# A change to a kernel

A Trainium2 kernel in Tile. Each change is traced through the code before it is run; then its result is given, and at the end why.

## The inputs

From the reference program:

~~~python
D_MODEL = 1024
BATCH = 1
SEQ = 2048
DEPTH = 1
D_MIX = D_MODEL
HEAD_DIM = 64
W_A = D_MIX // 4
W_B = D_MIX // 4
W_C = D_MIX - W_A - W_B
N_HEADS_A = W_A // HEAD_DIM
N_Q_HEADS = W_C // HEAD_DIM
GQA_GROUP = 4
N_KV_HEADS = N_Q_HEADS // GQA_GROUP
KV_W = N_KV_HEADS * HEAD_DIM
CHUNK = 128
CONV_WIDTH = 31
CONV_PAD = CONV_WIDTH // 2
WINDOW = 128
BLOCK = 128
N_BUCKETS = 32
MAX_DISTANCE = 128
LN_EPS = 1e-5
NEG_INF = -1e30
DEEPNORM_ALPHA = (2 * DEPTH) ** 0.25
DEEPNORM_BETA = (8 * DEPTH) ** -0.25
SPLITS = (W_A, W_A, W_A,
          W_B, W_B, W_B,
          W_C, KV_W, KV_W, W_C)
D_IN = 3 * W_A + 3 * W_B + 2 * W_C + 2 * KV_W
ATTN_WIDTH = 3 * D_MODEL // 4
N_ATTN_HEADS = ATTN_WIDTH // HEAD_DIM
CONV_WIDTH_2 = D_MODEL - ATTN_WIDTH
MIX_WIDTH = ATTN_WIDTH + CONV_WIDTH_2
IN_WIDTH = 4 * ATTN_WIDTH + 4 * CONV_WIDTH_2
CONV_K = 3
DILATED_PATTERNS = ((128, 1), (512, 4), (2048, 16))
ROPE_THETA = 10000.0
NORM_EPS = 1e-6
_drawn_inputs = setup_inputs
def setup_inputs(seed=0):
    out = dict(first_inputs(seed))
    for name, value in second_inputs(seed + 1).items():
        if name != "x":
            out[name + "_2"] = value
    return out
def setup_inputs(seed=0):
    import zlib
    import numpy as np
    out = dict(_drawn_inputs(seed))
    spreads = {}
    factors = {'gmlp_ln_g': 7.308,
     'gmlp_ln_b': 8.0,
     'b_spatial': 3.601,
     'conv_b': 8.0,
     'conv_ln_g': 6.17,
     'conv_ln_b': 8.0,
     'attn_sink': 64.0,
     'rel_bias': 3.238,
     'norm_pre_g_2': 3.735,
     'norm_post_g_2': 46.444}
    for name, (base, spread) in spreads.items():
        noise = np.random.default_rng([zlib.crc32(name.encode()), seed]).standard_normal(out[name].shape)
        drawn = base * np.exp(spread * noise) if base else spread * noise
        out[name] = __import__('jax').numpy.asarray(drawn.astype(out[name].dtype))
    for name, factor in factors.items():
        out[name] = (out[name] * factor).astype(out[name].dtype)
    return out
~~~

## The kernel

This version passes the check below.

~~~python
import itertools
import math
from contextlib import ExitStack
import numpy as np
import concourse.bass as bass
import concourse.tile as tile
from concourse import mybir
from concourse._compat import with_exitstack
from concourse.masks import make_identity
F = mybir.dt.float32
R = mybir.dt.float32r
AF = mybir.ActivationFunctionType
OP = mybir.AluOpType
AX = mybir.AxisListType
S = 2048
D = 1024
NEG = -1e30
ALPHA = 2.0 ** 0.25
GELU_C = math.sqrt(2.0 / math.pi)
@with_exitstack
def tile_hybrid(
    ctx: ExitStack,
    tc: tile.TileContext,
    x, ln_in_g, ln_in_b, w_in, gmlp_ln_g, gmlp_ln_b, w_spatial, b_spatial, conv_w, conv_b,
    conv_ln_g, conv_ln_b, attn_sink, rel_bias, w_out, post_ln_g, post_ln_b, norm_pre_g_2,
    w_in_2, conv_w_2, w_out_2, norm_post_g_2,
    c_cos, c_sin, c_hot, c_mask1, c_mask23, c_same,
    out,
):
    nc = tc.nc
    x = x[0]
    out = out[0]
    w_in = w_in[0]
    w_out = w_out[0]
    P = ctx.enter_context(tc.tile_pool(name="sb", bufs=1))
    dram = ctx.enter_context(tc.tile_pool(name="dram", bufs=1, space=bass.MemoryType.DRAM))
    psum = ctx.enter_context(tc.tile_pool(name="psum", bufs=1, space=bass.MemoryType.PSUM))
    BANKS = {"A": 3, "B": 2, "C": 2, "D": 1}
    def bank(tag):
        return psum.tile([128, 512], F, tag=tag, name="ps" + tag, bufs=BANKS[tag])
    def big(name, ty=F):
        return P.tile([128, 4096], ty, tag="big", name=name, bufs=10)
    def t2(name, ty=F):
        return P.tile([128, 512], ty, tag="t2", name=name, bufs=7)
    def wt(tag, ty, bufs):
        return P.tile([128, 8, 128], ty, tag=tag, name=tag, bufs=bufs)
    def small(name, shape, bufs=1):
        return P.tile(shape, F, tag=name, name=name, bufs=bufs)
    def dma(dst, src):
        nc.sync.dma_start(dst, src)
    def col(ap, n, name):
        t = small(name, [128, n])
        dma(t, ap.rearrange("(e p) -> p e", p=128))
        return t
    def row(dst, ap):
        n = dst.shape[-1]
        dma(dst, bass.AP(tensor=ap.tensor, offset=ap.offset, ap=[[0, dst.shape[0]], [1, n]]))
    def sub_lo(eng, dst, src, hi):
        eng.tensor_tensor(dst, src, hi.bitcast(F), op=OP.subtract)
    def copy(dst, src, **kw):
        nc.scalar.activation(dst, src, AF.Copy, **kw)
    def transpose4(pt, src):
        for t in range(4):
            nc.tensor.transpose(pt[:, t * 128:t * 128 + 128], src(t), ident)
    ident = small("ident", [128, 128])
    make_identity(nc, ident)
    mhalf = small("mhalf", [128, 4])
    nc.vector.memset(mhalf, -0.5)
    def rsqrt(dst, v, tmp):
        n = v.shape[1]
        nc.gpsimd.tensor_tensor(dst, v, mhalf[:, :n], op=OP.pow)
        nc.vector.tensor_tensor(tmp, dst, dst, op=OP.mult)
        nc.vector.scalar_tensor_tensor(tmp, tmp, -0.5, v, op0=OP.mult, op1=OP.mult)
        nc.vector.scalar_tensor_tensor(dst, tmp, 1.5, dst, op0=OP.add, op1=OP.mult)
    def dt(name, shape):
        return dram.tile(shape, F, name=name)
    d_qhi, d_qlo = dt("d_qhi", [512, S]), dt("d_qlo", [512, S])
    d_khi, d_klo = dt("d_khi", [128, S]), dt("d_klo", [128, S])
    d_v1 = dt("d_v1", [16, 128, 256])
    d_gu = dt("d_gu", [256, S])
    d_sp, d_yb, d_bg = dt("d_sp", [256, S]), dt("d_yb", [256, S]), dt("d_bg", [256, S])
    d_cg = dt("d_cg", [512, S])
    d_x1 = dt("d_x1", [S, D])
    d_q2hi, d_q2lo = dt("d_q2hi", [768, S]), dt("d_q2lo", [768, S])
    d_k2hi, d_k2lo = dt("d_k2hi", [768, S]), dt("d_k2lo", [768, S])
    d_v2, d_v2f = dt("d_v2", [S, 12, 128]), dt("d_v2f", [S, 12, 64])
    d_g2, d_cv2, d_o2 = dt("d_g2", [768, S]), dt("d_cv2", [256, S]), dt("d_o2", [768, S])
    d_bias = dt("d_bias", [128, 4096])
    rstd_s = small("rstd_s", [128, 16])
    nmr_s = small("nmr_s", [128, 16])
    def split_weights(ap):
        raw, hi, lo = wt("wraw", F, 1), wt("whi", R, 3), wt("wlo", R, 3)
        dma(raw, ap.rearrange("(k p) c -> p k c", p=128))
        copy(hi, raw)
        sub_lo(nc.gpsimd, lo, raw, hi)
        return hi, lo
    def group(w, cols, rhs, by_chunk=False):
        n = len(cols)
        if by_chunk:
            wps = [split_weights(w[:, c0:c0 + 128]) for c0 in cols]
        for i in range(4 * n):
            c, e = divmod(i, n) if by_chunk else (i % 4, i // 4)
            if not by_chunk and c == 0:
                wp = split_weights(w[:, cols[e]:cols[e] + 128])
            hi, lo = wps[e] if by_chunk else wp
            xh, xl = rhs[c]
            ps = bank("A")
            for k in range(8):
                nc.tensor.matmul(ps, hi[:, k], xh[:, k], start=k == 0, stop=False)
                nc.tensor.matmul(ps, hi[:, k], xl[:, k], start=False, stop=False)
                nc.tensor.matmul(ps, lo[:, k], xh[:, k], start=False, stop=k == 7)
            yield c, e, slice(c * 512, c * 512 + 512), ps
    def silu2(dst, ps):
        t = t2("t")
        nc.scalar.activation(t, ps, AF.Tanh, scale=0.5)
        nc.vector.scalar_tensor_tensor(dst if dst is not None else t, t, 1.0, ps, op0=OP.add, op1=OP.mult)
        return t
    def gelu2(dst, ps):
        u = t2("u")
        nc.scalar.activation(u, ps, AF.Square)
        nc.vector.tensor_scalar(u, u, 0.044715, 1.0, op0=OP.mult, op1=OP.add)
        nc.vector.tensor_tensor(u, u, ps, op=OP.mult)
        nc.scalar.activation(u, u, AF.Tanh, scale=GELU_C)
        nc.vector.scalar_tensor_tensor(dst, u, 1.0, ps, op0=OP.add, op1=OP.mult)
    def token_norm(tag, chunk, eps, btag):
        st, mv = small(tag + "st", [128, 4, 6], 2), small(tag + "mv", [128, 4, 2], 2)
        ve, tmp, rs = small(tag + "ve", [128, 4], 2), small(tag + "vt", [128, 4], 2), small(tag + "rs", [128, 4], 2)
        pts = []
        for hf in range(2):
            pt = bank(btag)
            for t in range(2):
                for e in range(2):
                    tt = hf * 2 + t
                    nc.tensor.transpose(pt[:, t * 256 + e * 128:t * 256 + e * 128 + 128], chunk[:, e, tt * 128:tt * 128 + 128], ident)
            for t in range(2):
                nc.vector.bn_stats(st[:, hf * 2 + t], pt[:, t * 256:t * 256 + 256])
                nc.vector.bn_aggr(mv[:, hf * 2 + t], st[:, hf * 2 + t])
            pts.append(pt)
        nc.vector.tensor_scalar(ve, mv[:, :, 1], eps, None, op0=OP.add)
        rsqrt(rs, ve, tmp)
        def normed(dst, t):
            nc.vector.tensor_scalar(dst, pts[t // 2][:, (t % 2) * 256:(t % 2) * 256 + 256], mv[:, t, 0:1], rs[:, t:t + 1], op0=OP.subtract, op1=OP.mult)
        return normed
    XT, XC = [], []
    def load_x(c):
        xc = big("xc").rearrange("p (t d) -> p t d", t=4)
        for t in range(4):
            dma(xc[:, t], x[c * 512 + t * 128:c * 512 + t * 128 + 128])
        XC.append(xc)
    load_x(0)
    g_in, b_in = col(ln_in_g, 8, "g_in"), col(ln_in_b, 8, "b_in")
    load_x(1)
    first = group(w_in, (1280, 1408, 2304), XT, True)
    def first_gates():
        for _ in range(3):
            c, e, cs, ps = next(first)
            t = silu2(None, ps)
            dma(d_bg[e * 128:e * 128 + 128, cs] if e < 2 else d_cg[0:128, cs], t)
    for c in range(4):
        xc = XC[c]
        st, mv = small("xst", [128, 4, 2, 6], 2), small("xmv", [128, 4, 2], 2)
        ve, tmp = small("xve", [128, 4], 2), small("xvt", [128, 4], 2)
        cs = slice(c * 4, c * 4 + 4)
        for t in range(4):
            for hf in range(2):
                nc.vector.bn_stats(st[:, t, hf], xc[:, t, hf * 512:hf * 512 + 512])
            nc.vector.bn_aggr(mv[:, t], st[:, t].rearrange("p a b -> p (a b)"))
        nc.vector.tensor_scalar(ve, mv[:, :, 1], 1e-5, None, op0=OP.add)
        rsqrt(rstd_s[:, cs], ve, tmp)
        nc.vector.scalar_tensor_tensor(nmr_s[:, cs], mv[:, :, 0], -1.0, rstd_s[:, cs], op0=OP.mult, op1=OP.mult)
        for t in range(4):
            i = c * 4 + t
            if t % 2:
                nc.vector.tensor_scalar(xc[:, t], xc[:, t], mv[:, t, 0:1], rstd_s[:, i:i + 1], op0=OP.subtract, op1=OP.mult)
            else:
                nc.scalar.activation(xc[:, t], xc[:, t], AF.Identity, bias=nmr_s[:, i:i + 1], scale=rstd_s[:, i:i + 1])
        xh, xl = (big(q, R).rearrange("p (k t) -> p k t", k=8) for q in ("xh", "xl"))
        for d in range(8):
            pt = bank("B")
            transpose4(pt, lambda t: xc[:, t, d * 128:d * 128 + 128])
            u = t2("u")
            nc.vector.tensor_scalar(u, pt, g_in[:, d:d + 1], b_in[:, d:d + 1], op0=OP.mult, op1=OP.add)
            nc.scalar.activation(xh[:, d], pt, AF.Identity, bias=b_in[:, d:d + 1], scale=g_in[:, d:d + 1])
            sub_lo(nc.gpsimd, xl[:, d], u, xh[:, d])
        XT.append((xh, xl))
        if c < 2:
            load_x(c + 2)
        if c:
            first_gates()
    first_gates()
    def glu(e, cs, ps):
        t = t2("t")
        nc.scalar.activation(t, ps, AF.Tanh, scale=0.5)
        nc.vector.scalar_tensor_tensor(y2[:, e, cs], t, 1.0, y2[:, e, cs], op0=OP.add, op1=OP.mult)
    y2 = big("y2").rearrange("p (e t) -> p e t", e=2)
    for c, e, cs, ps in group(w_in, (768, 1024, 896, 1152), XT):
        if e % 2 == 0:
            copy(y2[:, e // 2, cs], ps)
        else:
            glu(e // 2, cs, ps)
    sc = big("scr")
    acc = sc[:, 0:1024].rearrange("p (e t) -> p e t", e=2)
    yn = sc[:, 0:1024].rearrange("p (t c) -> p t c", t=4)
    gvs = [sc[:, 1024 + q * 1024:2048 + q * 1024] for q in range(2)]
    ws = sc[:, 3072:3584]
    bs = sc[:, 3584:3840].rearrange("p (a t) -> p a t", a=2)
    cw_raw = sc[0:31, 3840:4096]
    cwt = small("cwt", [128, 2, 31])
    dma(cw_raw, conv_w[0])
    pt = bank("C")
    for e in range(2):
        nc.tensor.transpose(pt[:, e * 32:e * 32 + 31], cw_raw[:, e * 128:e * 128 + 128], ident[:31, :31])
    nc.vector.tensor_scalar(cwt, pt[:, 0:64].rearrange("p (e k) -> p e k", e=2)[:, :, 0:31], 0.5, None, op0=OP.mult)
    cb, clg, clb = col(conv_b[0], 2, "cb"), col(conv_ln_g[0], 2, "clg"), col(conv_ln_b[0], 2, "clb")
    clg2, clb2 = small("clg2", [128, 2]), small("clb2", [128, 2])
    nc.vector.tensor_scalar(clg2, clg, 0.5, None, op0=OP.mult)
    nc.vector.tensor_scalar(clb2, clb, 0.5, None, op0=OP.mult)
    def conv_steps():
        for c in range(4):
            cs = slice(c * 512, c * 512 + 512)
            for e in range(2):
                nc.vector.tensor_scalar(acc[:, e], y2[:, e, cs], cwt[:, e, 15:16], cb[:, e:e + 1], op0=OP.mult, op1=OP.add)
                for k in range(31):
                    if k == 15:
                        continue
                    a = max(0, 15 - k - c * 512)
                    z = min(512, S + 15 - k - c * 512)
                    o = c * 512 + k - 15
                    if k % 3 == 0:
                        yield
                    nc.vector.scalar_tensor_tensor(acc[:, e, a:z], y2[:, e, o + a:o + z], cwt[:, e, k:k + 1], acc[:, e, a:z], op0=OP.mult, op1=OP.add)
            yield
            normed = token_norm("c", acc, 1e-5, "C")
            yield
            for t in range(4):
                normed(yn[:, t], t)
            for e in range(2):
                pt = bank("C")
                transpose4(pt, lambda t: yn[:, t, e * 128:e * 128 + 128])
                es = slice(e * 128, e * 128 + 128)
                cth, cu, bgt = t2("cth"), t2("cu"), t2("bgt")
                dma(bgt, d_bg[es, cs])
                nc.scalar.activation(cth, pt, AF.Tanh, bias=clb2[:, e:e + 1], scale=clg2[:, e:e + 1])
                nc.vector.tensor_scalar(cu, pt, clg[:, e:e + 1], clb[:, e:e + 1], op0=OP.mult, op1=OP.add)
                nc.vector.scalar_tensor_tensor(cu, cth, 1.0, cu, op0=OP.add, op1=OP.mult)
                nc.gpsimd.tensor_tensor(cu, cu, bgt, op=OP.mult)
                dma(d_yb[es, cs], cu)
                yield
    conv = conv_steps()
    def behind(units, each=1):
        for u in units:
            yield u
            for _ in range(each):
                next(conv, None)
    for q in range(2):
        for c, e, cs, ps in behind(group(w_in, (q * 128, 512 + q * 128), XT, True), 2):
            if e == 0:
                gu = t2("gu")
                gelu2(gu, ps)
            else:
                t = silu2(None, ps)
                nc.vector.tensor_tensor(gu, gu, t, op=OP.mult)
                dma(d_gu[q * 128:q * 128 + 128, cs], gu)
    glg, glb = col(gmlp_ln_g[0], 2, "glg"), col(gmlp_ln_b[0], 2, "glb")
    for h in range(4):
        row(bs[(h % 2) * 64:(h % 2) * 64 + 64, h // 2], b_spatial[0, h])
    wsr = t2("wsr").rearrange("p (h j) -> p h j", h=4)
    dma(wsr, w_spatial[0].rearrange("h i j -> i h j"))
    pt = bank("B")
    transpose4(pt, lambda h: wsr[:, h])
    copy(ws, pt)
    ones = t2("ones")[:, 0:64]
    nc.vector.memset(ones, 1.0)
    pt = bank("D")
    for h in range(4):
        nc.tensor.matmul(pt[(h % 2) * 64:(h % 2) * 64 + 64, h // 2 * 128:h // 2 * 128 + 128], ones, ws[:, h * 128:h * 128 + 128], start=True, stop=True)
    for q in range(2):
        nc.vector.scalar_tensor_tensor(bs[:, q], pt[:, q * 128:q * 128 + 128], glb[:, q:q + 1], bs[:, q], op0=OP.mult, op1=OP.add)
    def put_q(rows, cs, ps):
        hi, lo = t2("qh", R), t2("ql", R)
        copy(hi, ps, scale=0.125)
        nc.vector.scalar_tensor_tensor(lo, ps, 0.125, hi.bitcast(F), op0=OP.mult, op1=OP.subtract)
        dma(d_qhi[rows, cs], hi.bitcast(F))
        dma(d_qlo[rows, cs], lo.bitcast(F))
    for c, e, cs, ps in behind(group(w_in, (256, 384, 1536), XT, True)):
        gv = gvs[c % 2].rearrange("p (e t) -> p e t", e=2)
        if e == 2:
            put_q(slice(0, 128), cs, ps)
            continue
        gelu2(gv[:, e], ps)
        if e == 0:
            continue
        normed = token_norm("g", gv, 4e-5, "B")
        vn = gvs[c % 2].rearrange("p (t c) -> p t c", t=4)
        for t in range(4):
            normed(vn[:, t], t)
        for q in range(2):
            ps2 = bank("D")
            for t in range(4):
                for h in (2 * q, 2 * q + 1):
                    o = ps2[(h % 2) * 64:(h % 2) * 64 + 64, t * 128:t * 128 + 128]
                    nc.tensor.matmul(o, vn[:, t, h * 64:h * 64 + 64], ws[:, h * 128:h * 128 + 128], start=True, stop=True)
            gu, sv = t2("gu"), t2("sv")
            dma(gu, d_gu[q * 128:q * 128 + 128, cs])
            nc.vector.scalar_tensor_tensor(
                sv.rearrange("p (t i) -> p t i", t=4), ps2.rearrange("p (t i) -> p t i", t=4), glg[:, q:q + 1],
                bs[:, q].unsqueeze(1).to_broadcast([128, 4, 128]), op0=OP.mult, op1=OP.add)
            nc.gpsimd.tensor_tensor(sv, sv, gu, op=OP.mult)
            dma(d_sp[q * 128:q * 128 + 128, cs], sv)
    for c, e, cs, ps in behind(group(w_in, (1664, 1792, 1920), XT), 2):
        put_q(slice(128 + e * 128, 256 + e * 128), cs, ps)
    for c, e, cs, ps in behind(group(w_in, (2048, 2176), XT), 2):
        if e == 0:
            hi, lo = t2("kh", R), t2("kl", R)
            copy(hi, ps)
            sub_lo(nc.vector, lo, ps, hi)
            dma(d_khi[:, cs], hi.bitcast(F))
            dma(d_klo[:, cs], lo.bitcast(F))
        else:
            vf = t2("vf")
            copy(vf, ps)
            pt = bank("B")
            transpose4(pt, lambda t: vf[:, t * 128:t * 128 + 128])
            for q in range(2):
                vt = t2("vt1", R)
                src = pt[:, q * 256:q * 256 + 256].rearrange("p (v d) -> p v d", v=4)
                v4 = vt.rearrange("p (v d) -> p v d", v=4)
                copy(v4[:, :, 64:128], src)
                sub_lo(nc.vector, v4[:, :, 0:64], src, v4[:, :, 64:128])
                dst = d_v1[4 * c + 2 * q:4 * c + 2 * q + 2].rearrange("t p d -> p t d")
                dma(dst, vt.rearrange("p (t d) -> p t d", t=2).bitcast(F))
    relx = small("relx", [33, 8])
    nc.vector.memset(relx, NEG)
    dma(relx[0:32], rel_bias)
    hot = t2("hot")[0:33]
    dma(hot, c_hot)
    for h in range(8):
        rb, bv = t2("rb")[0:33, 0:128], t2("bv")
        nc.vector.tensor_copy(rb, relx[:, h:h + 1].to_broadcast([33, 128]))
        pb = bank("D")
        nc.tensor.matmul(pb, rb, hot, start=True, stop=True)
        nc.vector.tensor_copy(bv, pb)
        dma(d_bias[:, h * 512:h * 512 + 512], bv)
    def last_gates(n):
        for _ in range(n):
            c, e, cs, ps = next(last)
            t = silu2(None, ps)
            dma(d_cg[128 + e * 128:256 + e * 128, cs], t)
    last = behind(group(w_in, (2432, 2560, 2688), XT, True), 2)
    last_gates(6)
    for _ in conv:
        pass
    wo = [], []
    def split_wout(dst, raw, w, hf):
        raw = raw.rearrange("p (k c) -> p k c", k=8)
        hi, lo = (big(q, R).rearrange("p (k c) -> p k c", k=8) for q in ("woh", "wol"))
        src = w[:, hf * 512:hf * 512 + 512].rearrange("(k p) c -> p k c", p=128)
        for j in range(4):
            js = slice(2 * j, 2 * j + 2)
            dma(raw[:, js], src[:, js])
            copy(hi[:, js], raw[:, js])
            sub_lo(nc.vector if j % 2 else nc.gpsimd, lo[:, js], raw[:, js], hi[:, js])
        dst[0].append(hi)
        dst[1].append(lo)
    def out_proj(hf, mh, ml, wo, tag):
        ps = bank(tag)
        hi, lo = wo[0][hf], wo[1][hf]
        for k in range(8):
            nc.tensor.matmul(ps, mh[:, k], hi[:, k], start=k == 0, stop=False)
            nc.tensor.matmul(ps, mh[:, k], lo[:, k], start=False, stop=False)
            nc.tensor.matmul(ps, ml[:, k], hi[:, k], start=False, stop=k == 7)
        return ps
    T = [big("arena%d" % i) for i in range(6)]
    bias = T[0][:, 0:3072].rearrange("p (h k) -> p h k", h=8)
    ag, ab, pg, pb = T[0][:, 3072:4096], T[1][:, 3072:4096], T[5][:, 2048:3072], T[5][:, 3072:4096]
    XR = [T[5][:, 0:1024], T[5][:, 1024:2048], T[2][:, 3072:4096]]
    dma(bias, bass.AP(tensor=d_bias.tensor, offset=d_bias.offset + 127, ap=[[4095, 128], [512, 8], [1, 384]]))
    sink = small("sink", [128, 8])
    row(sink, attn_sink[0])
    def band(b):
        k0, k1 = max(b - 1, 0), min(b + 1, 15)
        return k0, k1 - k0 + 1
    def attn_load(b):
        k0, nk = band(b)
        n = nk * 128
        bsl, kw = slice(b * 128, b * 128 + 128), slice(k0 * 128, k0 * 128 + n)
        A = T[3 + b % 2]
        Y = A[:, 0:1024].rearrange("p (h t) -> p h t", h=8)
        XX = A[:, 1024:1792].rearrange("p (v t) -> p v t", v=2)
        KL = A[:, 1792:2176]
        for kv in range(2):
            hr, lr = slice(kv * 64, kv * 64 + 64), slice((1 - kv) * 64, (1 - kv) * 64 + 64)
            qs = slice(kv * 256, kv * 256 + 256)
            dma(Y[hr, 4 * kv:4 * kv + 4], d_qhi[qs, bsl].rearrange("(h d) t -> d h t", d=64))
            dma(Y[lr, 4 * kv:4 * kv + 4], d_qlo[qs, bsl].rearrange("(h d) t -> d h t", d=64))
            dma(XX[kv * 64:kv * 64 + 64, :, :n], d_khi[:, kw].rearrange("(v d) t -> d v t", d=64))
        dma(KL[:, :n], d_klo[:, kw])
        return Y.bitcast(R), XX.bitcast(R), KL.bitcast(R)
    def val_load(b):
        k0, nk = band(b)
        bsl = slice(b * 128, b * 128 + 128)
        A = T[3 + b % 2]
        V = A[:, 2176:2944].rearrange("p (t d) -> p t d", t=3)
        cg, sy = A[:, 2944:3456], A[:, 3456:3968].rearrange("p (e t) -> p e t", e=4)
        dma(V[:, :nk], d_v1[k0:k0 + nk].rearrange("t p d -> p t d"))
        dma(cg.rearrange("p (e t) -> p e t", e=4), d_cg[:, bsl].rearrange("(e p) t -> p e t", p=128))
        dma(sy[:, 0:2], d_sp[:, bsl].rearrange("(e p) t -> p e t", p=128))
        dma(sy[:, 2:4], d_yb[:, bsl].rearrange("(e p) t -> p e t", p=128))
        return V.bitcast(R), cg, sy
    def scores1(b, loaded):
        k0, nk = band(b)
        n, ko = nk * 128, (k0 - (b - 1)) * 128
        Y, XX, KL = loaded
        s = T[1 + b % 2][:, 0:3072].rearrange("p (h k) -> p h k", h=8)
        m, dn, es = small("m", [128, 8], 2), small("dn", [128, 8], 2), small("es", [128, 8], 2)
        for h in range(8):
            kv = h // 4
            hr = slice(kv * 64, kv * 64 + 64)
            ps = bank("A")
            nc.tensor.matmul(ps[:, :n], Y[:, h], XX[:, kv, :n], start=True, stop=False)
            nc.tensor.matmul(ps[:, :n], Y[hr, h], KL[hr, :n], start=False, stop=True)
            nc.vector.tensor_tensor_reduce(
                out=s[:, h, :n], in0=ps[:, :n], in1=bias[:, h, ko:ko + n], scale=1.0, scalar=-3e38,
                op0=OP.add, op1=OP.max, accum_out=m[:, h:h + 1])
        for q in range(2):
            g = slice(4 * q, 4 * q + 4)
            nc.vector.tensor_tensor(m[:, g], m[:, g], sink[:, g], op=OP.max)
            nc.vector.tensor_tensor(es[:, g], sink[:, g], m[:, g], op=OP.subtract)
            nc.vector.tensor_scalar(m[:, g], m[:, g], -1.0, None, op0=OP.mult)
            for h in range(4 * q, 4 * q + 4):
                nc.scalar.activation(s[:, h, :n], s[:, h, :n], AF.Exp, bias=m[:, h:h + 1], accum_out=dn[:, h:h + 1])
            nc.scalar.activation(es[:, g], es[:, g], AF.Exp)
            nc.vector.tensor_tensor(dn[:, g], dn[:, g], es[:, g], op=OP.add)
            nc.vector.reciprocal(dn[:, g], dn[:, g])
            for h in range(4 * q, 4 * q + 4):
                nc.gpsimd.tensor_scalar(s[:, h, :n], s[:, h, :n], dn[:, h:h + 1], 1.0, op0=OP.mult, op1=OP.mult)
        return s
    def values1(b, s, loaded):
        k0, nk = band(b)
        V, cg, sy = loaded
        mh, ml = wt("whi", R, 3), wt("wlo", R, 3)
        mix = t2("mix")
        for kv in range(2):
            po = bank("D")
            for kt in range(nk):
                pt = bank("B")
                transpose4(pt, lambda g: s[:, 4 * kv + g, kt * 128:kt * 128 + 128])
                th, tl = t2("pTh", R), t2("pTl", R)
                copy(th, pt)
                sub_lo(nc.vector, tl, pt, th)
                vv = V[:, kt, kv * 128:kv * 128 + 128]
                nc.tensor.matmul(po, vv, th, start=kt == 0, stop=False)
                nc.tensor.matmul(po, vv, tl, start=False, stop=kt == nk - 1)
            ot = t2("ot")[0:64].rearrange("p (a b t) -> p a b t", a=2, b=2)
            p4 = po.rearrange("p (a b t) -> p a b t", a=2, b=2)
            copy(ot, p4[64:128])
            for pr in range(2):
                nc.vector.tensor_tensor(mix[pr * 64:pr * 64 + 64, kv * 256:kv * 256 + 256].rearrange("p (a t) -> p a t", a=2), p4[0:64, :, pr], ot[:, :, pr], op=OP.add)
        nc.vector.tensor_tensor(mix, mix, cg, op=OP.mult)
        for q, sc_, src in ((0, 0.25, sy), (1, 0.5, mix.rearrange("p (e t) -> p e t", e=4))):
            qs = slice(4 * q, 4 * q + 4)
            copy(mh[:, qs], src, scale=sc_)
            nc.vector.scalar_tensor_tensor(ml[:, qs], src, sc_, mh[:, qs].bitcast(F), op0=OP.mult, op1=OP.subtract)
        return mh, ml
    def output1(b, mixed):
        bsl = slice(b * 128, b * 128 + 128)
        xr = XR[b % 3]
        st, mv, sm = small("ost", [128, 2, 6], 2), small("omv", [128, 2], 2), small("osm", [128, 4], 2)
        for hf in range(2):
            ps = out_proj(hf, *mixed, wo, "C")
            hs = slice(hf * 512, hf * 512 + 512)
            nc.vector.tensor_tensor(xr[:, hs], xr[:, hs], ps, op=OP.add)
            nc.vector.bn_stats(st[:, hf], xr[:, hs])
        nc.vector.bn_aggr(mv, st.rearrange("p a b -> p (a b)"))
        nc.vector.tensor_scalar(sm[:, 0:1], mv[:, 1:2], 1e-5, None, op0=OP.add)
        rsqrt(sm[:, 1:2], sm[:, 0:1], sm[:, 2:3])
        nc.vector.tensor_scalar(xr, xr, mv[:, 0:1], sm[:, 1:2], op0=OP.subtract, op1=OP.mult)
        nc.gpsimd.tensor_tensor(xr, xr, pg, op=OP.mult)
        nc.gpsimd.tensor_tensor(xr, xr, pb, op=OP.add)
        dma(d_x1[bsl], xr)
    def residual(b):
        xr = XR[b % 3]
        dma(xr, x[b * 128:b * 128 + 128])
        nc.scalar.activation(xr, xr, AF.Identity, bias=nmr_s[:, b:b + 1], scale=rstd_s[:, b:b + 1])
        nc.gpsimd.tensor_tensor(xr, xr, ag, op=OP.mult)
        nc.gpsimd.tensor_tensor(xr, xr, ab, op=OP.add)
    qk = attn_load(0)
    s_next = scores1(0, qk)
    vv_next = val_load(0)
    qk = attn_load(1)
    last_gates(2)
    split_wout(wo, T[2], w_out, 0)
    last_gates(4)
    split_wout(wo, T[5], w_out, 1)
    row(ag, ln_in_g)
    row(ab, ln_in_b)
    row(pg, post_ln_g[0])
    row(pb, post_ln_b[0])
    nc.vector.tensor_scalar(ag, ag, ALPHA, None, op0=OP.mult)
    nc.vector.tensor_scalar(ab, ab, ALPHA, None, op0=OP.mult)
    def r4(t):
        return t.rearrange("p (r i) -> p r i", r=4)
    def at(t, rs, w):
        return t[rs].rearrange("p (r i) -> p r i", r=4)[:, :, 128 * w:128 * w + 128]
    g2 = col(norm_pre_g_2, 8, "g2")
    HT = []
    def norm2(w):
        xc = big("xc2").rearrange("p (r d) -> p r d", r=4)
        src = d_x1[w * 512:w * 512 + 512].rearrange("(p r) d -> p r d", r=4)
        for r in range(4):
            dma(xc[:, r], src[:, r])
        hh, hl = (big(q, R).rearrange("p (k t) -> p k t", k=8) for q in ("hh", "hl"))
        ms, mq = small("ms", [128, 4], 2), small("mq", [128, 4, 2], 2)
        rs, tmp = small("hrs", [128, 4], 2), small("hvt", [128, 4], 2)
        for t in range(4):
            for q in range(2):
                nc.scalar.activation(hh[:, 2 * t + q], xc[:, t, q * 512:q * 512 + 512], AF.Square, accum_out=mq[:, t, q:q + 1])
        nc.vector.tensor_tensor(ms, mq[:, :, 0], mq[:, :, 1], op=OP.add)
        nc.vector.tensor_scalar(ms, ms, 1.0 / D, 1e-6, op0=OP.mult, op1=OP.add)
        rsqrt(rs, ms, tmp)
        for t in range(4):
            nc.vector.tensor_scalar(xc[:, t], xc[:, t], rs[:, t:t + 1], None, op0=OP.mult)
        for d in range(8):
            pt = bank("B")
            transpose4(pt, lambda t: xc[:, t, d * 128:d * 128 + 128])
            copy(hh[:, d], pt, scale=g2[:, d:d + 1])
            nc.vector.scalar_tensor_tensor(hl[:, d], pt, g2[:, d:d + 1], hh[:, d].bitcast(F), op0=OP.mult, op1=OP.subtract)
        HT.append((hh, hl))
    def gates2(cols):
        for w, e, _, ps in group(w_in_2, cols, HT, True):
            t = silu2(None, ps)
            r0 = cols[e] - 2304
            dma(at(d_g2, slice(r0, r0 + 128), w), r4(t))
            yield
    def ahead(gen, n):
        for _ in range(n):
            next(gen)
    mixed = None
    for b in range(17):
        s_now, vals = s_next, vv_next
        if b < 15:
            s_next = scores1(b + 1, qk)
            vv_next = val_load(b + 1)
            if b < 14:
                qk = attn_load(b + 2)
        if b < 16:
            residual(b)
        if b:
            output1(b - 1, mixed)
        if b < 16:
            mixed = values1(b, s_now, vals)
        if b == 15:
            norm2(0)
    gates = gates2((2304, 2432, 2560))
    norm2(1)
    ahead(gates, 3)
    norm2(2)
    ahead(gates, 3)
    norm2(3)
    ahead(gates, 6)
    cs_t = big("cs").rearrange("p (q t) -> p q t", q=2)
    dma(cs_t[:, 0], c_cos)
    dma(cs_t[:, 1], c_sin)
    rw2 = big("rope").rearrange("p (n t) -> p n t", n=8)
    step = 0
    for j in range(3):
        for c0, sc_, dhi, dlo in ((0, 0.125, d_q2hi, d_q2lo), (768, 1.0, d_k2hi, d_k2lo)):
            for w, e, ws, ps in group(w_in_2, (c0 + j * 256, c0 + j * 256 + 128), HT):
                sw, tt = rw2[:, step % 4], rw2[:, 4 + step % 4]
                step += 1
                hi, lo = t2("rhi", R), t2("rlo", R)
                for q in range(4):
                    copy(sw[(q ^ 1) * 32:(q ^ 1) * 32 + 32], ps[q * 32:q * 32 + 32])
                nc.vector.tensor_tensor(tt, ps, cs_t[:, 0, ws], op=OP.mult)
                nc.gpsimd.tensor_tensor(sw, sw, cs_t[:, 1, ws], op=OP.mult)
                nc.vector.tensor_tensor(tt, tt, sw, op=OP.add)
                copy(hi, tt, scale=sc_)
                nc.vector.scalar_tensor_tensor(lo, tt, sc_, hi.bitcast(F), op0=OP.mult, op1=OP.subtract)
                rsl = slice(j * 256 + e * 128, j * 256 + e * 128 + 128)
                dma(at(dhi, rsl, w), r4(hi).bitcast(F))
                dma(at(dlo, rsl, w), r4(lo).bitcast(F))
        for w, e, ws, ps in group(w_in_2, (1536 + j * 256, 1664 + j * 256), HT):
            vf = t2("vf")
            copy(vf, ps)
            pt = bank("B")
            transpose4(pt, lambda r: vf[:, r * 128:r * 128 + 128])
            vt = t2("vt2f")
            copy(vt, pt)
            dma(d_v2f[w * 512:w * 512 + 512, 4 * j + 2 * e:4 * j + 2 * e + 2].rearrange("(p r) h d -> p r h d", r=4), vt.rearrange("p (r h d) -> p r h d", r=4, h=2))
            for q in range(2):
                vt = t2("vt2", R)
                src = pt[:, q * 256:q * 256 + 256].rearrange("p (v d) -> p v d", v=4)
                v4 = vt.rearrange("p (v d) -> p v d", v=4)
                copy(v4[:, :, 64:128], src)
                sub_lo(nc.vector, v4[:, :, 0:64], src, v4[:, :, 64:128])
                dst = d_v2[w * 512:w * 512 + 512, 4 * j + 2 * e:4 * j + 2 * e + 2].rearrange("(p r) h d -> p r h d", r=4)[:, 2 * q:2 * q + 2]
                dma(dst, vt.rearrange("p (r h d) -> p r h d", r=2, h=2).bitcast(F))
    cw2, cw2r = small("cw2", [128, 2, 3]), t2("cw2r")[0:3, 0:256]
    dma(cw2r, conv_w_2)
    pt = bank("B")
    for e in range(2):
        nc.tensor.transpose(pt[:, e * 4:e * 4 + 3], cw2r[:, e * 128:e * 128 + 128], ident[:3, :3])
    nc.vector.tensor_copy(cw2, pt[:, 0:8].rearrange("p (e k) -> p e k", e=2)[:, :, 0:3])
    for j in range(2):
        u = big("u2").rearrange("p (k t) -> p k t", k=8)
        o = 3072 + j * 128
        for w, e, _, ps in group(w_in_2, (o, o + 512), HT):
            us = u[:, 2:6, 128 * w:128 * w + 128]
            if e == 0:
                copy(us, r4(ps))
            else:
                nc.vector.tensor_tensor(us, us, r4(ps), op=OP.mult)
        nc.vector.memset(u[:, 0:2, 0:1], 0.0)
        nc.vector.tensor_copy(u[:, 0:2, 1:512], u[:, 4:6, 0:511])
        for k in range(4):
            nc.vector.tensor_scalar(u[:, k], u[:, k], cw2[:, j, 0:1], None, op0=OP.mult)
            for i in (1, 2):
                nc.vector.scalar_tensor_tensor(u[:, k], u[:, k + i], cw2[:, j, i:i + 1], u[:, k], op0=OP.mult, op1=OP.add)
        for w, e, _, ps in group(w_in_2, (o + 256, o + 768), HT):
            ys = u[:, 0:4, 128 * w:128 * w + 128]
            if e == 0:
                nc.vector.tensor_tensor(ys, ys, r4(ps), op=OP.mult)
            else:
                t = silu2(None, ps)
                nc.vector.tensor_tensor(ys, ys, r4(t), op=OP.mult)
        dma(d_cv2[j * 128:j * 128 + 128], u[:, 0:4].rearrange("p r i -> p (r i)"))
    for _ in gates2((2688, 2816, 2944)):
        pass
    cst = wt("wraw", F, 1).rearrange("p a b -> p (a b)")
    mask1, same, dm, mask23 = cst[:, 0:256], cst[:, 256:384], cst[:, 384:388], cst[:, 512:1024]
    dma(mask1, c_mask1)
    dma(mask23, c_mask23)
    dma(cst[:, 256:388], c_same)
    YN, ZZ, VV = big("YN", R), big("ZZ", R), big("VV", R)
    VB = VV[:, 0:2048].rearrange("p (n d) -> p n d", n=16)
    split1 = VV[:, 2048:3072], VV[:, 3072:4096]
    VC = {}
    PA, PB = big("PA"), big("PB")
    P1 = [PA[:, 0:2048], PA[:, 2048:4096], PB[:, 0:2048]]
    gp2, rp2 = PB[:, 2048:3072], PB[:, 3072:4096]
    PC = [big("PC%d" % i) for i in range(3)]
    sums_t = wt("whi", F, 3).rearrange("p a b -> p (a b)")
    heads = {}
    def load_qk(h):
        hs = slice(h * 64, h * 64 + 64)
        odd = h % 2
        hr, lr = slice(odd * 64, odd * 64 + 64), slice(64 - odd * 64, 128 - odd * 64)
        YX = big("YX", R)
        Yp, Xp = YX[:, 0:2048], YX[:, 2048:4096]
        Yn, Zp = YN[:, odd * 2048:odd * 2048 + 2048], ZZ[:, (h // 2 % 2) * 2048:(h // 2 % 2) * 2048 + 2048]
        dma(Yp[hr].bitcast(F), d_q2hi[hs])
        dma(Yp[lr].bitcast(F), d_q2lo[hs])
        if not odd:
            dma(Zp.bitcast(F), d_k2lo[h * 64:h * 64 + 128])
        dma(Xp[0:64].bitcast(F), d_k2hi[hs])
        dma(Xp[64:128].bitcast(F), d_k2hi[hs])
        nc.vector.tensor_copy(Yn.rearrange("p (b r i) -> p b r i", r=4, i=32), Yp.bitcast(F).rearrange("p (r b i) -> p b r i", r=4, i=32))
        heads[h] = (Yp, Xp, Yn, Zp[hr], hr)
    def load_vc(h):
        VC[h] = wt("wlo", F, 3).rearrange("p a (b d) -> p (a b) d", b=2)
        for r in range(4):
            dma(VC[h][:, r * 4:r * 4 + 4], d_v2f[:, h].rearrange("(w p r) d -> r p w d", r=4, p=128)[r])
    def load_vb(h):
        for r in range(4):
            dma(VB[r * 32:r * 32 + 32].bitcast(F), d_v2[:, h].rearrange("(b i r) d -> r i b d", r=4, i=32)[r])
    tags = itertools.cycle('BBD')
    def exchange(dst, src):
        Z, C = small("Z", [128, 4, 2, 4], 2), small("C", [128, 4, 2, 4], 2)
        nc.vector.tensor_tensor(Z, src.unsqueeze(1).to_broadcast([128, 4, 2, 4]), dm.unsqueeze(2).unsqueeze(3).to_broadcast([128, 4, 2, 4]), op=OP.mult)
        pe = bank("D")[:, 0:32]
        nc.tensor.matmul(pe, same, Z.rearrange("p r w b -> p (r w b)"), start=True, stop=True)
        nc.vector.tensor_tensor(C, pe.rearrange("p (r w b) -> p r w b", r=4, w=2), dm.unsqueeze(1).unsqueeze(2).to_broadcast([128, 4, 2, 4]), op=OP.mult)
        nc.vector.tensor_reduce(dst, C, op=OP.add, axis=AX.X)
    class Unit:
        def __init__(self, u):
            self.u = u
            self.h, self.half = divmod(u, 2)
            self.w0 = 2 * self.half
            self.p1 = P1[u % 3].rearrange("p (b k) -> p b k", b=8)
            self.po = {}
        def pc(self, r, w):
            n0 = 128 * self.w0 + 128
            n, o = (n0, r * n0) if w == self.w0 else (n0 + 128, 4 * n0 + r * (n0 + 128))
            return PC[self.u % 3][:, o:o + n]
        def own1(self, i):
            return 0 if 8 * self.half + i else 128
        def score1(self, i):
            if i == 0:
                self.X1, self.X2 = small("X1", [128, 2, 8], 3), small("X2", [128, 2, 8], 3)
            Yp, Xp, Yn, Zp, hr = heads[self.h]
            X4, Z4 = (t.rearrange("p (r b i) -> p b r i", r=4, i=32) for t in (Xp, Zp))
            b = 8 * self.half + i
            ps = bank("A")
            t0 = 0 if b else 1
            n = (2 - t0) * 128
            bsl = slice(b * 128, b * 128 + 128)
            ks = slice(b - 1 + t0, b + 1)
            nc.tensor.matmul(ps[:, :n], Yn[:, bsl], X4[:, ks], start=True, stop=False)
            nc.tensor.matmul(ps[:, :n], Yn[hr, bsl], Z4[:, ks], start=False, stop=True)
            nc.vector.tensor_tensor_reduce(
                out=self.p1[:, i, t0 * 128:256], in0=ps[:, :n], in1=mask1[:, t0 * 128:256], scale=1.0, scalar=-3e38,
                op0=OP.add, op1=OP.max, accum_out=self.X1[:, 0, i:i + 1])
        def score2(self, i):
            Yp, Xp, Yn, Zp, hr = heads[self.h]
            w, r = self.w0 + i // 4, i % 4
            ps = bank("A")
            n = 128 * w + 128
            qs = slice(r * 512 + w * 128, r * 512 + w * 128 + 128)
            nc.tensor.matmul(ps[:, :n], Yp[:, qs], Xp[:, r * 512:r * 512 + n], start=True, stop=False)
            nc.tensor.matmul(ps[:, :n], Yp[hr, qs], Zp[:, r * 512:r * 512 + n], start=False, stop=True)
            k = r * 2 + i // 4
            nc.vector.tensor_tensor_reduce(
                out=self.pc(r, w), in0=ps[:, :n], in1=mask23[:, 512 - n:512], scale=1.0, scalar=-3e38,
                op0=OP.add, op1=OP.max, accum_out=self.X2[:, 0, k:k + 1])
        def maxima(self):
            M, nm = small("M", [128, 8], 2), small("nm", [128, 2, 8], 3)
            self.nm = nm
            exchange(M.rearrange("p (r w) -> p r w", r=4), self.X1[:, 0].rearrange("p (w b) -> p w b", b=4))
            nc.vector.tensor_tensor(M, M, self.X2[:, 0], op=OP.max)
            nc.vector.tensor_scalar(nm[:, 1], M, -1.0, None, op0=OP.mult)
            exchange(nm[:, 0].rearrange("p (w b) -> p b w", b=4), nm[:, 1].rearrange("p (r w) -> p w r", r=4))
        def exp1(self, i):
            v = self.p1[:, i, self.own1(i):256]
            nc.scalar.activation(v, v, AF.Exp, bias=self.nm[:, 0, i:i + 1], accum_out=self.X1[:, 1, i:i + 1])
        def exp2(self, i):
            w, r = self.w0 + i // 4, i % 4
            k = r * 2 + i // 4
            v = self.pc(r, w)
            nc.scalar.activation(v, v, AF.Exp, bias=self.nm[:, 1, k:k + 1], accum_out=self.X2[:, 1, k:k + 1])
        def put1(self, w):
            wl = 4 * (w - self.w0)
            po = self.po[w] = bank("C")
            th, tl = split1 if w % 2 == 0 else (wt(q, R, 3).rearrange("p a b -> p (a b)") for q in ("whi", "wlo"))
            for j, blk in enumerate((((0, 1), (1, 0), (2, 1), (3, 0)), ((1, 1), (2, 0), (3, 1), (0, 0)))):
                if w == 0 and j:
                    blk = blk[:3]
                pt = bank(next(tags))
                for i, (b, own) in enumerate(blk):
                    nc.tensor.transpose(pt[:, i * 128:i * 128 + 128], self.p1[:, wl + b, own * 128:own * 128 + 128], ident)
                n = len(blk) * 128
                js = slice(j * 512, j * 512 + n)
                copy(th[:, js], pt[:, :n])
                sub_lo(nc.vector, tl[:, js], pt[:, :n], th[:, js])
                yield
            p4 = po.rearrange("p (r b i) -> p r b i", r=4, b=4)
            def products(kb, src, b0, nb):
                for T_ in (th, tl):
                    rhs = T_[:, src:src + nb * 128].rearrange("p (b r i) -> p r b i", b=nb, r=4)
                    nc.tensor.matmul(p4[:, :, b0:b0 + nb], VB[:, 4 * w + kb], rhs, start=kb == 0 and T_ is th, stop=False)
            products(0, 0, 0, 2)
            products(2, 256, 2, 2)
            products(1, 512, 1, 2)
            if w:
                products(-1, 896, 0, 1)
            products(3, 768, 3, 1)
            yield
        def put2(self, w):
            po = self.po[w]
            blocks = [(r, kb) for r in range(4) for kb in range(w + 1)]
            for j in range(w + 1):
                pt = bank(next(tags))
                for i, (r, kb) in enumerate(blocks[4 * j:4 * j + 4]):
                    nc.tensor.transpose(pt[:, i * 128:i * 128 + 128], self.pc(r, w)[:, kb * 128:kb * 128 + 128], ident)
                th = t2("pT")
                copy(th, pt)
                for i, (r, kb) in enumerate(blocks[4 * j:4 * j + 4]):
                    nc.tensor.matmul(po[0:64, r * 128:r * 128 + 128], VC[self.h][:, r * 4 + kb], th[:, i * 128:i * 128 + 128], start=False, stop=j == w and i == 3)
                if j == w:
                    nc.tensor.matmul(po[64:128, 0:2], ident[0:1, 64:128], ident[0:1, 0:2], start=False, stop=True)
                yield
            ot = sums_t[0:64, (w % 2) * 512:(w % 2) * 512 + 512]
            copy(ot, po[64:128])
            nc.vector.tensor_tensor(ot, po[0:64], ot, op=OP.add)
            dma(at(d_o2, slice(self.h * 64, self.h * 64 + 64), w), r4(ot))
            yield
        def sums(self):
            h, half, w0 = self.h, self.half, self.w0
            if h % 2 == 0:
                den[half] = small("den%d" % half, [128, 2, 8], 2)
            dn = den[half][:, h % 2]
            exchange(dn.rearrange("p (r w) -> p r w", r=4), self.X1[:, 1].rearrange("p (w b) -> p w b", b=4))
            nc.vector.tensor_tensor(dn, dn, self.X2[:, 1], op=OP.add)
            if h % 2 == 0:
                return
            nc.vector.reciprocal(den[half], den[half])
            pt = bank("D")
            nc.tensor.transpose(pt[0:16, 0:128], den[half].rearrange("p h k -> p (h k)"), ident)
            rt = small("rt", [16, 128])
            copy(rt, pt[0:16, 0:128])
            d_rd = dt("d_rd%d" % self.u, [16, 128])
            dma(d_rd, rt)
            for q in range(2):
                dma(rp2[q * 64:q * 64 + 64], bass.AP(tensor=d_rd.tensor, offset=d_rd.offset + q * 1024, ap=[[0, 64], [1, 1024]]))
            es = slice((h - 1) * 64, h * 64 + 64)
            gsl = d_g2[es].rearrange("p (r i) -> p r i", r=4)[:, :, w0 * 128:w0 * 128 + 256]
            g4 = gp2.rearrange("p (r i) -> p r i", r=4)
            dma(g4, gsl)
            nc.gpsimd.tensor_tensor(gp2, gp2, rp2, op=OP.mult)
            dma(gsl, g4)
    den = {}
    events = []
    def at_time(t, f, *a):
        events.append((t, len(events), f, a))
    LAG, DEL = 0.2, 0.0
    for u in range(24):
        U = Unit(u)
        n0 = 128 * U.w0 + 128
        cols = [1024, 1024, 4 * n0, 4 * (n0 + 128)]
        tot = float(sum(cols))
        ends = np.cumsum([0] + cols) / tot
        for q in range(4):
            a, d = ends[q], (ends[q + 1] - ends[q])
            for i in range(4):
                k = (q % 2) * 4 + i
                at_time(u - 1 + a + d * i / 4, U.score1 if q < 2 else U.score2, k)
                at_time(u + DEL + a + d * i / 4, U.exp1 if q < 2 else U.exp2, k)
            w = U.w0 + q % 2
            gen = U.put1(w) if q < 2 else U.put2(w)
            n = 3 if q < 2 else w + 2
            for i in range(n):
                at_time(u + DEL + a + d + LAG + d * i / n * 0.999, next, gen, None)
        at_time(u + DEL - 0.0001, U.maxima)
        at_time(u + DEL + 1.1, U.sums)
    for h in range(12):
        at_time(2 * h - 2.5 if h else -2, load_qk, h)
        at_time(2 * h - 0.44 + LAG + DEL if h else -0.2, load_vb, h)
        at_time(2 * h + LAG + DEL + 0.365 if h else -0.4, load_vc, h)
    wo2 = [], []
    fin = {}
    def load_wout2(hf):
        split_wout(wo2, big("wor"), w_out_2, hf)
    def load_gain():
        fin["g"] = wt("wraw", F, 1).rearrange("p a b -> p (a b)")
        row(fin["g"], norm_post_g_2)
    def load_out2(w):
        xr = big("xr2").rearrange("p (r d) -> p r d", r=4)
        mx = big("mx").rearrange("p (e r t) -> p e r t", e=8, r=4)
        gt = big("gt")[:, 0:3072].rearrange("p (e r t) -> p e r t", e=6, r=4)
        for e in range(2):
            dma(mx[:, 6 + e], at(d_cv2, slice(e * 128, e * 128 + 128), w))
        for e in range(5):
            es = slice(e * 128, e * 128 + 128)
            dma(mx[:, e], at(d_o2, es, w))
            dma(gt[:, e], at(d_g2, es, w))
        es = slice(640, 768)
        dma(mx[:, 5], at(d_o2, es, w))
        dma(gt[:, 5], at(d_g2, es, w))
        for r in range(4):
            dma(xr[:, r], d_x1[w * 512:w * 512 + 512].rearrange("(p r) d -> p r d", r=4)[:, r])
        fin[w] = xr, mx, gt
    def out2(w, r):
        xr, mx, gt = fin[w]
        gp = fin["g"]
        nc.gpsimd.tensor_tensor(mx[:, 0:6, r], mx[:, 0:6, r], gt[:, :, r], op=OP.mult)
        mh, ml = wt("whi", R, 3), wt("wlo", R, 3)
        copy(mh, mx[:, :, r], scale=0.5)
        nc.vector.scalar_tensor_tensor(ml, mx[:, :, r], 0.5, mh.bitcast(F), op0=OP.mult, op1=OP.subtract)
        sm, sv = small("fsm", [128, 2], 2), small("fsv", [128, 4], 2)
        pss = []
        for hf in range(2):
            ps = out_proj(hf, mh, ml, wo2, "AC"[hf])
            nc.scalar.activation(t2("junk"), ps, AF.Square, accum_out=sm[:, hf:hf + 1])
            pss.append(ps)
        nc.vector.tensor_tensor(sv[:, 0:1], sm[:, 0:1], sm[:, 1:2], op=OP.add)
        nc.vector.tensor_scalar(sv[:, 0:1], sv[:, 0:1], 1.0 / D, 1e-6, op0=OP.mult, op1=OP.add)
        rsqrt(sv[:, 1:2], sv[:, 0:1], sv[:, 2:3])
        for hf in range(2):
            hsl = slice(hf * 512, hf * 512 + 512)
            yo = t2("yo")
            nc.vector.scalar_tensor_tensor(yo, pss[hf], sv[:, 1:2], gp[:, hsl], op0=OP.mult, op1=OP.mult)
            nc.gpsimd.tensor_tensor(xr[:, r, hsl], xr[:, r, hsl], yo, op=OP.add)
        dma(out[w * 512:w * 512 + 512].rearrange("(p r) d -> p r d", r=4)[:, r], xr[:, r])
    at_time(22.2, load_wout2, 0)
    at_time(23.05, load_wout2, 1)
    at_time(23.4, load_gain)
    at_time(23.41, load_out2, 0)
    at_time(23.9, load_out2, 1)
    for w in range(4):
        if w > 1:
            at_time(25 + w - 1.4, load_out2, w)
        for r in range(4):
            at_time(25 + w + 0.25 * r, out2, w, r)
    for t, _, f, a in sorted(events, key=lambda e: e[:2]):
        f(*a)
def _consts():
    f = np.float32
    w, r, p = np.meshgrid(np.arange(4), np.arange(4), np.arange(128), indexing="ij")
    t = (512 * w + 4 * p + r).reshape(-1)
    inv = (f(10000.0) ** (-np.arange(32, dtype=f) * f(2.0) / f(64))).astype(f)
    ang = (t.astype(f)[None, :] * inv[:, None]).astype(f).astype(np.float64)
    cos, sin = np.cos(ang).astype(f), np.sin(ang).astype(f)
    cos = np.concatenate([cos] * 4, 0)
    sin = np.concatenate([-sin, sin, -sin, sin], 0)
    rel = np.arange(512) - 255
    n = np.abs(rel)
    large = 8 + np.array([sum(a * a >= 64 * 2 ** k for k in range(1, 64)) for a in n])
    bucket = np.where(rel > 0, 16, 0) + np.where(n < 8, n, np.minimum(large, 15))
    hot = np.zeros((33, 512), f)
    hot[bucket, np.arange(512)] = 1.0
    hot[:, n > 128] = 0.0
    hot[32, n > 128] = 1.0
    tq = np.arange(128)[:, None]
    o, r, i = np.meshgrid(np.arange(2), np.arange(4), np.arange(32), indexing="ij")
    dist = 4 * (tq % 32) + tq // 32 - (128 * (o - 1) + 4 * i + r).reshape(1, -1)
    mask1 = np.where((dist >= 0) & (dist <= 128), 0.0, NEG).astype(f)
    dist = tq - (np.arange(512)[None, :] - 384)
    mult = ((dist >= 0) & (dist <= 128)).astype(int) + ((dist >= 0) & (dist % 4 == 0))
    mask23 = np.where(mult == 0, NEG, np.where(mult == 2, math.log(2.0), 0.0)).astype(f)
    q = np.arange(128)[:, None]
    same = q % 32 == np.arange(128)[None, :] % 32
    d = np.arange(4)[None, :] == q // 32
    same = np.concatenate([same, d], 1).astype(f)
    return {"c_cos": cos, "c_sin": sin, "c_hot": hot, "c_mask1": mask1, "c_mask23": mask23, "c_same": same}
_INS = ['x', 'ln_in_g', 'ln_in_b', 'w_in', 'gmlp_ln_g', 'gmlp_ln_b', 'w_spatial', 'b_spatial', 'conv_w', 'conv_b',
        'conv_ln_g', 'conv_ln_b', 'attn_sink', 'rel_bias', 'w_out', 'post_ln_g', 'post_ln_b', 'norm_pre_g_2',
        'w_in_2', 'conv_w_2', 'w_out_2', 'norm_post_g_2']
_CONSTS = ['c_cos', 'c_sin', 'c_hot', 'c_mask1', 'c_mask23', 'c_same']
_OUTS = [((1, 2048, 1024), 'float32')]
def _build(inputs):
    import concourse.bacc as _bacc
    import concourse.tile as _tile
    nc = _bacc.Bacc("TRN2", target_bir_lowering=False, num_devices=1)
    arrays, args = {}, []
    given = dict(inputs)
    given.update(_consts())
    for name in _INS + _CONSTS:
        a = np.ascontiguousarray(given[name])
        arrays[f"in_{name}_dram"] = a
        args.append(nc.dram_tensor(f"in_{name}_dram", a.shape, mybir.dt.from_np(a.dtype), kind="ExternalInput").ap())
    for i, (shape, dtype) in enumerate(_OUTS):
        args.append(nc.dram_tensor(f"out_{i}_dram", shape, mybir.dt.from_np(np.dtype(dtype)), kind="ExternalOutput").ap())
    with _tile.TileContext(nc) as tc:
        tile_hybrid(tc, *args)
    return nc, arrays
def kernel(**inputs):
    from concourse.bass_utils import run_bass_kernel_spmd as _run
    nc, arrays = _build(inputs)
    r = _run(nc, [arrays], core_ids=[0])
    return r.results[0]["out_0_dram"]
~~~

## The check

Each version is built for the chip and then run in the instruction-level simulator with its race detector on. The run must end, and the outputs must be finite and agree with the reference within bounds. A version can fail by a data race, a semaphore race, a deadlock, NaN or inf, wrong values, a read of memory that it has not written, or a refusal by the build. The simulator fills memory that was never written with NaN and refuses most reads of bytes that still belong to an earlier tile. Tile gives a tile its slot at its first write; tiles of one tag take their slots in the order in which the code first writes them, while other ready work may be reordered; a deadlock over slots is found when the kernel is built.

## Change 1, to the kernel above

~~~diff
--- before.py
+++ after.py
@@ -801,7 +801,7 @@
     events = []
     def at_time(t, f, *a):
         events.append((t, len(events), f, a))
-    LAG, DEL = 0.2, 0.0
+    LAG, DEL = 0.4, 0.35
     for u in range(24):
         U = Unit(u)
         n0 = 128 * U.w0 + 128
~~~

### Trace

1. One hunk: `LAG, DEL = 0.2, 0.0` becomes `0.4, 0.35`. These are sort keys for `events`. Shifted are `exp1`/`exp2`, `maxima` and `sums` (by DEL, +0.35), and `put1`/`put2`, `load_vb` and `load_vc` (by both, +0.55). Not shifted: `score1`/`score2`, `load_qk`, and the tail (`load_wout2`, `load_gain`, `load_out2`, `out2`). Buffers touched include P1, PC, X1, X2, nm, VB, VC, tags t2/whi/wlo/big/wraw, banks B/C/D, d_o2, d_g2.

2. Does a later unit's score overwrite P1 before its reader is emitted? The columns are 1024, 1024, 512, 1024 (half 0, ends .286, .571, .714, 1) and 1024, 1024, 1536, 2048 (half 1, ends .182, .364, .636, 1). The last put1 of unit u starts at u+.75+.571 and ends by u+1.61. Unit u+3 writes the same P1 from u+2. This closes.

3. PC: put2 for half 1 ends near u+2.05, and the unit u+3 score2 begins at u+2.57. For half 0 it ends near u+1.94, against u+2.36. X1 and X2 have 3 buffers: `sums` at u+1.45 precedes u+2. nm also has 3 buffers. These close.

4. VB: `load_vb` for head h is at 2h+.31. The previous head's last product is at 2h-1+.75+.364+.121 = 2h+.235. The new head's first product is after 2h+1.03. VC is at 2h+1.115, and its first put2 is at 2h+1.464. VC tiles are keyed by h, and wlo holds one VC plus two short-lived tl tiles. This closes.

5. Bank C: every put1/put2 moves by the same .55, so the order of the two po tiles is unchanged. Bank D tiles are consumed before each `yield`. `out2(0, 0)` at 25.0 precedes the last put2 step of unit 23 at 23+1.75+.291 = 25.04. By then po for w=2 (24.59) is free, so its C bank is available. This closes.

6. Now the unshifted tail: is d_o2 complete when `load_out2(0)` runs at 23.41? Head 11, window 0 belongs to unit 22, w=0. `at_time(u + DEL + a + d + LAG + d * i / n * 0.999, next, gen, None)` with q=2, a+d=.714, d=.143, n=2 gives 23.464 and 23.536. The second step executes `dma(at(d_o2, slice(self.h * 64, ...), w), r4(ot))`. Before the change it was at 22.986, ahead of 23.41; now it is after.

7. `load_out2(0)` executes `dma(mx[:, 5], at(d_o2, es, w))` with es = 640..767, covering rows 704..767 of head 11. No earlier instruction writes those rows at window 0: heads 0 to 10 write other rows, and unit 23 writes windows 2 and 3. Tile follows code order, so the later store becomes a write-after-read successor. The load gets never-written DRAM.

8. The same for w=1: `load_out2(1)` at 23.9; unit 22, w=1 has q=3, d=.286, n=3, last step at 23.75+.190 = 23.940. Head 11 is unwritten there too. Windows 2 and 3 load at 25.6 and 26.6, after 25.04.

9. d_g2: `sums` of unit 22 is at 23.45, after 23.41 (before: 23.1). So `gt[:, 5]` at w=0 lacks the reciprocal denominators for heads 10 and 11. This alone gives finite wrong values.

10. Can the new write-after-read edges make a slot cycle at build? Requests on "big": wor, woh, wol, wor, woh, wol, xr, mx, gt make gt the 9th. Releases without `sums(22)`: two YX, YN, ZZ, PC0, two wor, PA, VV, nine in all. VV needs only put1 of unit 23, whose po waits on copies and adds, not on the d_o2 store. Hence gt of w=0 is obtained, then `sums(22)` can store. For w=1, PC1, PB and PC2 follow: PC2 is released by PE transposes without the delayed ot store, and PB by `sums(23)`, which touches windows 2 and 3. No cycle appears. `load_gain` on wraw waits for `sums(23)`, which does not need it.

11. Where do the unwritten bytes go? `nc.gpsimd.tensor_tensor(mx[:, 0:6, r], ..., gt[:, :, r], op=OP.mult)` takes the NaN fill, `copy(mh, mx[:, :, r], scale=0.5)` passes it on, and `out_proj` contracts over all partitions, so every output column of the token rows in windows 0 and 1 turns NaN.

12. Ranking: the unwritten d_o2 read is certain in code order and surfaces as NaN; the missing denominators (step 9) would be only finite error, masked by it. The dependencies are ordered, so no race is expected, and no build cycle was found. Forecast: NaN on the way to the output, with an unwritten-read report as the nearest alternative.

Verdict before the run: it produces NaN or inf (chance of passing: 3 in 100).

### Result

The version produced NaN or inf.

~~~text
NonfiniteError: d_o2_89 has 32768 nan elements, 50%
~~~

## Trying a fix

Steps 6 to 8 found this. The 32768 NaN elements of `d_o2_89` are 64 rows by 512, half of the 128-row load `mx[:, 5]`: head 11. Both early `load_out2` events must follow unit 22's stores and `sums`, so they need the change's shift.

~~~diff
--- before.py
+++ after.py
@@ -874,6 +874,6 @@
     at_time(23.05, load_wout2, 1)
     at_time(23.4, load_gain)
-    at_time(23.41, load_out2, 0)
-    at_time(23.9, load_out2, 1)
+    at_time(23.21 + LAG + DEL, load_out2, 0)
+    at_time(23.7 + LAG + DEL, load_out2, 1)
     for w in range(4):
         if w > 1:
~~~

The loads move to 23.96 and 24.45, after the last window 0 and 1 stores of head 11 (23.536, 23.940) and `sums` of unit 22 (23.45). Windows 2 and 3 already load after 25.04. The order of requests on "big" stays the same, and its releases need nothing from the moved loads, so no new cycle is expected. A race or slot fault hidden by the NaN remains the main risk, a small one. Chance of passing: 90 in 100.

The patched version passed the check.

The run confirms the order: loads at 23.96 and 24.45 follow head 11's stores and `sums` of unit 22, no cycle stopped the build, and no race appeared in the simulator; the patched version was not run on a chip. This cures the fault and keeps `LAG, DEL = 0.4, 0.35`. Both keys lie later than the order requires: one above 23.536 for window 0 and one above 23.940 for window 1 would do. The loads at 25.6 and 26.6 keep fixed keys, which a larger shift could overtake.

## Why change 1 failed

The rule that decides it comes from the code: `sorted(events, key=lambda e: e[:2])` fixes code order, and Tile takes dependencies in that order, so a load emitted ahead of its store becomes the earlier access. With LAG 0.2 and DEL 0.0 the window 0 store, at 22.986, came before its load.

A chip would be harmed too (not run): the load would take whatever bytes DRAM held, and the late store cannot correct it.

The trace in hindsight. Steps 6 and 7 decided it. Two slips, neither with an effect. Steps 1 and 4 shift `load_vb` and `load_vc` for every head ("load_vb for head h is at 2h+.31"), but `if h else` leaves head 0 at -0.2 and -0.4. Step 10 lists the requests on `big` in the order of the tile() calls ("xr, mx, gt make gt the 9th"), but a slot is given at the first write, and `load_out2` writes mx first, then gt, then xr: gt is the 8th and xr the 9th.

The runs settle step 10: no build cycle stopped either version. Step 11's spread to the output was not run, since the check objected at d_o2. Step 9's second fault holds in code order (23.45 after 23.41), though no run showed it alone; the patched version lacks it, with the window 0 load at 23.96.

To carry over. When a change moves the time keys of producers in a sorted event list, recompute the last store of each region and compare it with every consumer whose key is fixed or moves by a smaller amount, including in-place DRAM updates such as `sums` on d_g2.
